# A change to a kernel

A Trainium2 kernel in raw Bass. Each change is traced through the code before it is run; then its result is given, and at the end why.

## The inputs

From the reference program:

~~~python
D_MODEL = 1024
BATCH = 1
SEQ = 512
DEPTH = 2
CHUNK = 64
HEAD_DIM = 64
CONV_WIDTH = 4
ROPE_THETA = 10000.0
EPS = 1e-6
N_BRANCH = 4
LRU_WIDTH = D_MODEL
LRU_BLOCKS = D_MODEL // HEAD_DIM
LRU_BLOCK = LRU_WIDTH // LRU_BLOCKS
LRU_C = 8.0
SSD_WIDTH = D_MODEL
SSD_HEAD_DIM = 64
SSD_HEADS = SSD_WIDTH // SSD_HEAD_DIM
SSD_GROUPS = 2
SSD_STATE = 128
SSD_CONV_CH = SSD_WIDTH + 2 * SSD_GROUPS * SSD_STATE
SWA_HEADS = D_MODEL // HEAD_DIM
SWA_KV_HEADS = 4
SWA_WIDTH = SWA_HEADS * HEAD_DIM
SWA_KV_WIDTH = SWA_KV_HEADS * HEAD_DIM
WINDOW = 128
WINDOW_CHUNKS = WINDOW // CHUNK
DIFF_HEADS = D_MODEL // (2 * HEAD_DIM)
DIFF_WIDTH = DIFF_HEADS * 2 * HEAD_DIM
Q_BLOCK = 128
IN_SIZES = (LRU_WIDTH, LRU_WIDTH,
            SSD_WIDTH, SSD_CONV_CH, SSD_HEADS,
            SWA_WIDTH, SWA_KV_WIDTH, SWA_KV_WIDTH, SWA_WIDTH,
            DIFF_WIDTH, DIFF_WIDTH, DIFF_WIDTH, DIFF_WIDTH,
            N_BRANCH * D_MODEL)
D_IN = sum(IN_SIZES)
~~~

The reference program's inputs, by name, type and shape:

~~~text
x: float32 [1, 512, 1024]
pre_norm_g: float32 [2, 1024]
w_in: float32 [2, 1024, 15376]
b_merge: float32 [2, 4096]
lru_conv_w: float32 [2, 4, 1024]
lru_conv_b: float32 [2, 1024]
lru_w_r: float32 [2, 16, 64, 64]
lru_b_r: float32 [2, 1024]
lru_w_i: float32 [2, 16, 64, 64]
lru_b_i: float32 [2, 1024]
lru_lambda: float32 [2, 1024]
ssd_conv_w: float32 [2, 4, 1536]
ssd_conv_b: float32 [2, 1536]
ssd_dt_bias: float32 [2, 16]
ssd_a_log: float32 [2, 16]
ssd_d: float32 [2, 16]
ssd_norm_g: float32 [2, 1024]
swa_sinks: float32 [2, 16]
diff_lq1: float32 [2, 64]
diff_lk1: float32 [2, 64]
diff_lq2: float32 [2, 64]
diff_lk2: float32 [2, 64]
diff_norm_g: float32 [2, 128]
w_branch: float32 [2, 4, 1024, 1024]
w_out: float32 [2, 1024, 1024]
post_norm_g: float32 [2, 1024]
~~~

## The kernel

This version passes the check below. Parts that the changes do not touch are left out, as marked.

~~~python
import math
from contextlib import ExitStack
import numpy as np
import concourse.bass as bass
from concourse import mybir
F32 = mybir.dt.float32
F16 = mybir.dt.float16
BF16 = mybir.dt.bfloat16
ACT = mybir.ActivationFunctionType
ALU = mybir.AluOpType
AX = mybir.AxisListType.X
P = 128
D = 1024
S = 512
L = 2
KT = D // P
ST = S // P
HD = 64
# ... lines 19 to 31 left out
PANELS = []
# ... lines 33 to 54 left out
SLOT = {(k, i): p for p, (k, i, _, _) in enumerate(PANELS)}
# ... lines 56 to 62 left out
SSD_SLOT = [16, 17, 18, 19, 21, 22, 23, 24]
SSD_END = {20: 0, 25: 1}
TURN_OF = {SLOT[("conv", _i)] + (2 if _i == 8 else 1): _i for _i in (8, 0, 2, 4, 6)}
SWA0 = SLOT[("qc", 0)] + 3
DIFF0 = SLOT[("qd", 0)] + 5
DIFF_END = {DIFF0 + 4 * h + 4: h for h in range(4)}
CONV_SLOTS = [p for p in range(NP) if PANELS[p][0] in ("xa", "conv")]
GATES_AT = 2
SCAN_SLOT = {(SLOT[("vc", 0)] if _j == 3 else SLOT[("ga", _j)] + 2): _j for _j in range(4)}
# ... lines 72 to 89 stand in the diff
}
ENTERED_BY_PARTS = {"xn_T", "h_hi", "h_lo"}
def at(name, n, layer):
    return (layer - (name in ENTERED_BY_PARTS)) * PER_LAYER[name] + n
# ... lines 94 to 120 left out
def gate_uses(tile):
    return sum(PANELS[t // 2][0] in ("ga", "z", "gc", "gd") for t in range(tile + 1))
def conv_tiles(p):
# ... lines 124 to 130 stand in the diff
def program(nc, x, w_in, w_branch, w_out, w_r, w_i, cols_a, cols_b, rows, post_g, consts, out):
    ctx = ExitStack()
    with ctx:
        def sb(name, shape, dt=F32):
            return ctx.enter_context(nc.sbuf_tensor(name, shape, dt))
        xres = sb("xres", [P, ST, D])
        hT = sb("hT", [P, 2, KT, S], F16)
        M = sb("M", [P, 8, S])
        ys = sb("ys", [P, 2, 4096])
        X = sb("X", [P, 11264])
        Y = sb("Y", [P, 8416])
        stage = sb("stage", [P, NS, KT, PW])
        wsp = sb("wsp", [P, NB, 2, KT, PW], F16)
        G = sb("G", [P, 2, S])
        T = sb("T", [P, 1024])
        K = sb("K", [P, K_KEPT])
        rowp = sb("rowp", [P, R_N])
# ... lines 148 to 161 stand in the diff
        Y_HI = [half(0, 0), half(1, 0)]
        Y_LO = [half(0, 1), half(1, 1)]
        cbuf, rbuf, wbuf, abuf = (M[:, 2 * i:2 * i + 2, :] for i in range(4))
        lru_mem = ys[:, 1, :].rearrange("p (t s) -> p t s", s=S)
        vbuf, gbuf, hbuf = (lru_mem[:, 2 * i:2 * i + 2, :] for i in range(3))
        BT = X[:, 0:1024].rearrange("p (g s) -> p g s", g=2)
        CT = X[:, 1024:2048].rearrange("p (g s) -> p g s", g=2)
        Bseq = X[:, 2048:3072].rearrange("p (c n) -> p c n", c=ST)
# ... lines 170 to 186 left out
        kC, kloC = stacked(Y[:, 0:1024]), stacked(Y[:, 1024:2048])
        vC = Y[:, 2048:3072].rearrange("p (c n) -> p c n", c=ST)
        vE = Y[:, 7168:8192].rearrange("p (c n) -> p c n", c=ST)
        qC = [Y[:, 3072 + 1024 * b:4096 + 1024 * b].bitcast(F16).rearrange("p (u c t n) -> p t u c n", u=2, c=8, t=2) for b in range(2)]
        qC_chunks = [Y[:, 3072 + 1024 * b:4096 + 1024 * b].bitcast(F16).rearrange("p (u c n) -> p u c n", u=2, c=8) for b in range(2)]
        gC = [Y[:, 5120 + 1024 * b:6144 + 1024 * b].rearrange("p (u s) -> p u s", u=2) for b in range(2)]
# ... lines 193 to 199 stand in the diff
        dtv, dta, cs, ecs, dend, cdec = (Y[:, 7296 + 64 * i:7360 + 64 * i].rearrange("p (c j) -> p c j", c=ST) for i in range(6))
# ... lines 201 to 207 stand in the diff
        dO = Y[:, 4096:5120].rearrange("p (n e) -> p n e", n=8)
        dy = Y[:, 5120:6144].rearrange("p (u s) -> p u s", u=2)
        dsq = Y[:, 8192:8320].bitcast(BF16).rearrange("p (e n) -> p e n", e=2)
        pg = Y[:, 0:1024]
        Mseq = M[:, :, :].rearrange("p a b -> p (a b)").rearrange("p (s n) -> p s n", s=ST)
        rowsA, rowsB = X[0:A_N, 8192:8192 + P], X[0:B_N, 8192 + P:8192 + 2 * P]
        wo = X[:, 0:8192].bitcast(F16).rearrange("p (h k n) -> p h k n", h=2, k=KT)
# ... lines 215 to 235 left out
        names = ["cols_in", "first_in", "step_in", "second_in", "rows_in", "first_turned", "first_cols", "first_hi",
                 "first_lo", "first_par", "xn_ready", "stored", "wbd_zero", "wbd_in", "post_in", "load0", "load1",
                 "hi_done", "lo_done", "tile_done", "act_free", "dve_free", "gate_ready", "act_chain", "dve_chain",
                 "pool_chain", "xn_T", "h_hi", "h_lo", "dt_raw", "sp_in", "sp_exp", "dta_ready", "cs_done",
                 "cs_ready", "dec_ready", "lru_par", "conv_first", "lru_gates", "lru_a", "lru_v", "lru_w", "lru_a2",
                 "lru_vv", "lru_ww", "lru_beta", "lru_bw", "lru_y", "y_hi", "y_lo", "conv_tanh", "conv_silu",
                 "xt_done", "xt_read", "rope_dma", "rope_sin", "rope_done", "rope_hi", "rope_lo", "rope_stack",
                 "ssd_tri", "ssd_x", "ssd_g", "ssd_exp", "ssd_mt", "ssd_y", "ssd_read", "ssd_out", "ssd_st",
# ... lines 244 to 252 stand in the diff
            if p < OUT0:
                return wsp[:, p % NB, h]
            return wo[:, h, :, PW * (p - OUT0):PW * (p - OUT0) + PW]
# ... lines 256 to 322 left out
        def turned_lo(dve, layer, last):
            for k in range(KT):
                dve.wait_ge(s["h_hi"], at("h_hi", KT * last + k + 1, layer))
                tokens = late if last else early
                dve.scalar_tensor_tensor(out=hT[:, 1, k, tokens], in0=turned_at(k, last), scalar=colA[:, A_G + k:A_G + k + 1],
                                         in1=hT[:, 0, k, tokens], op0=ALU.mult, op1=ALU.subtract).then_inc(s["h_lo"], 1)
# ... lines 329 to 331 left out
        def _(sp):
# ... lines 333 to 340 left out
            sp.dma_start(Y[:, 0:K_N - K_KEPT], consts[:, K_KEPT:K_N]).then_inc(s["masks_in"], 16)
            sp.dma_start(K[:, K_COS:K_KEPT], consts[:, K_COS:K_KEPT]).then_inc(s["tables_in"], 16)
            def one_layer(layer, nxt):
# ... lines 344 to 349 left out
                sp.wait_ge(s["wbd_zero"], at("wbd_zero", 1, layer))
                for r, w in enumerate((w_r, w_i)):
                    for o in range(2):
# ... lines 353 to 360 stand in the diff
                        sp.wait_ge(s["rope_lo"], at("rope_lo", 2 * rope_index(p - 4) + 2, layer))
                        for t, (own, other) in enumerate(((slice(0, HD), slice(HD, P)), (slice(HD, P), slice(0, HD)))):
                            if kind == "kc":
# ... lines 364 to 383 left out
                else:
# ... lines 385 to 388 left out
                    sp.wait_ge(s["stored"], 32 * ST)
# ... lines 390 to 392 left out
        def _(pe):
            pe.wait_ge(s["consts_in"], 16)
            start_tensor(pe, 0)
            def one_layer(layer, nxt):
                def mm(o, a, b, start, stop):
                    return pe.matmul(o, a, b, start=start, stop=stop, skip_group_check=True)
                def wait_bank(tile):
                    if tile < 4 and layer > 0:
                        pe.wait_ge(s["dve_free"], at("dve_free", dve_frees(2 * NP - 4 + tile), layer - 1))
                    if tile >= 4:
                        if freed_by_vector(tile - 4):
                            pe.wait_ge(s["dve_free"], at("dve_free", dve_frees(tile - 4), layer))
# ... lines 405 to 431 left out
                def tile_product(p, u):
# ... lines 433 to 439 left out
                    if p - 1 in DIFF_END:
                        pe.wait_ge(s["df_y"], at("df_y", 2 * DIFF_END[p - 1] + u + 1, layer))
# ... lines 442 to 473 left out
                def before(p):
                    if p in SSD_SLOT:
# ... lines 476 to 480 left out
                        if q > 0:
                            pe.wait_ge(s["ssd_read"], at("ssd_read", q, layer))
                            pe.wait_ge(s["ssd_st"], at("ssd_st", q - (q > 3), layer))
                        if q == 4:
# ... lines 485 to 497 stand in the diff
                            pe.wait_ge(s["sw_n"], at("sw_n", n + 1, layer))
                            if n >= 2:
                                pe.wait_ge(s["sw_y"], at("sw_y", n - 1, layer))
# ... lines 501 to 529 left out
                    if DIFF0 <= p < DIFF0 + 16:
                        for e in range(2):
# ... lines 532 to 537 left out
                            if n >= 2:
                                pe.wait_ge(s["df_or"], at("df_or", n - 1, layer))
# ... lines 540 to 545 left out
                            last.then_inc(s["df_s"], 1)
                def between(p):
                    if p == 0:
# ... lines 549 to 555 left out
                        last.then_inc(s["dt_raw"], 1)
                    if p == SUMS_IN:
                        pe.wait_ge(s["lru_v"], at("lru_v", 2, layer))
                        pe.wait_ge(s["lru_w"], at("lru_w", 2, layer))
# ... lines 560 to 566 stand in the diff
                        pe.wait_ge(s["ssd_mt"], at("ssd_mt", q + 1, layer))
                        pe.wait_ge(s["ssd_x"], at("ssd_x", q + 1, layer))
                        for j in range(8):
                            mm(PS[:, 4, HD * j:HD * j + HD], est[:, j, :], xdt[:, j, :], True, True)
                        if c > 0:
                            pe.wait_ge(s["ssd_st"], at("ssd_st", 3 * g + c, layer))
                            last = mm(PS[:, 6, :], CT[:, g, c * P:c * P + P], state.rearrange("p j n -> p (j n)"), True, True)
                        if c < 3:
                            last = mm(PS[:, 5, :], Bseq[:, c, g * P:g * P + P], xw.rearrange("p j n -> p (j n)"), True, True)
                        last.then_inc(s["ssd_out"], 1)
# ... lines 577 to 597 left out
                def gates(p):
                    if p > 0 and PANELS[p - 1][0] == "ga":
                        for u in range(2):
                            t = 2 * PANELS[p - 1][1] + u
                            if t == 0:
                                pe.wait_ge(s["wbd_in"], at("wbd_in", 64, layer))
                                pe.wait_ge(s["dt_raw"], at("dt_raw", 1, layer))
                                pe.wait_ge(s["dta_ready"], at("dta_ready", 1, layer))
                            if t == 2:
                                pe.wait_ge(s["dec_ready"], at("dec_ready", 1, layer))
                            if t >= 2:
                                pe.wait_ge(s["lru_w"], at("lru_w", t - 1, layer))
                                pe.wait_ge(s["lru_v"], at("lru_v", t - 1, layer))
                            pe.wait_ge(s["dve_free"], at("dve_free", dve_frees(2 * SLOT[("xa", t // 2)] + u), layer))
                            mm(PS[:, 4 + 2 * u, :], wbd[:, t, 0, :], cbuf[:, u, :], True, True)
                            mm(PS[:, 5 + 2 * u, :], wbd[:, t, 1, :], cbuf[:, u, :], True, True).then_inc(s["lru_gates"], 1)
                def middle(p):
                    if p in TURN_OF:
                        i = TURN_OF[p]
                        for u in range(2):
                            n = [8, 0, 2, 4, 6].index(i) * 2 + u
                            pe.wait_ge(s["conv_silu"], at("conv_silu", conv_tiles(SLOT[("conv", i)]) - 8 + 1 + u, layer))
# ... lines 620 to 623 left out
                            if p in SSD_SLOT and u == 0:
                                pe.wait_ge(s["ssd_st"], at("ssd_st", SSD_SLOT.index(p) + 1, layer))
# ... lines 626 to 629 left out
                    if p in SSD_END:
                        g = SSD_END[p]
                        pe.wait_ge(s["ssd_norm"], at("ssd_norm", g + 1, layer))
# ... lines 633 to 743 left out
        def _(act):
# ... lines 745 to 766 left out
            def one_layer(layer, nxt):
                def link(ins):
                    chain[0] += 1
                    ins.then_inc(s["act_chain"], 1)
                    act.wait_ge(s["act_chain"], chain[0])
# ... lines 772 to 780 left out
                def evacuate(p, u):
# ... lines 782 to 785 left out
                    if kind in ("ga", "z", "gc", "gd", "mg"):
                        n = gate_writes(tile)
                        if n >= 2:
                            act.wait_ge(s["dve_free"], at("dve_free", dve_frees(gate_user(n - 2)), layer))
# ... lines 790 to 821 left out
                    elif kind == "out":
                        square = 3072 + S * (2 * i + u)
                        act.activation(Y[:, square:square + S], bank, ACT.Square, accum_out=part[:, i, u:u + 1]).then_inc(s["out_sq"], 1)
                def square(g, c):
                    act.wait_ge(s["ssd_y"], at("ssd_y", 4 * g + c + 1, layer))
                    link(act.activation(squares, z[g][:, c, :], ACT.Square, accum_out=gss[:, c:c + 1]))
# ... lines 828 to 838 stand in the diff
                def exponentials(p):
                    if DIFF0 <= p < DIFF0 + 16:
                        for e in range(2):
# ... lines 842 to 844 left out
                            act.activation(dE[:, e, 0, 0:nk], PS[:, 4 + 2 * e, 0:nk], ACT.Exp, bias=dm[:, e, 0:1], accum_out=dsum[:, e, 0:1])
# ... lines 846 to 856 left out
                def before(p):
                    if p in SCAN_SLOT:
                        for u in range(2):
                            t = 2 * SCAN_SLOT[p] + u
                            act.wait_ge(s["lru_y"], at("lru_y", t + 1, layer))
                            copy(Y_HI[0][:, t, :], hbuf[:, u, :]).then_inc(s["y_hi"], 1)
                    if p > 0 and PANELS[p - 1][0] == "ga":
                        j = PANELS[p - 1][1]
                        act.wait_ge(s["lru_par"], at("lru_par", 1, layer))
                        for u in range(2):
                            t = 2 * j + u
                            act.wait_ge(s["lru_gates"], at("lru_gates", t + 1, layer))
# ... lines 869 to 877 left out
                    if p > 0 and PANELS[p - 1][0] == "conv":
                        for u in range(2):
                            n = conv_tiles(p - 1) + u
                            act.wait_ge(s["dve_free"], at("dve_free", dve_frees(2 * (p - 1) + u), layer))
# ... lines 882 to 884 left out
                    if SWA0 <= p < SWA0 + 8:
                        for e in range(2):
# ... lines 887 to 891 left out
                            act.activation(sd[:, e], sd[:, e], ACT.Exp).then_inc(s["sw_e"], 1)
                    if p in DIFF_END:
                        mean = dss[:, DIFF_END[p] % 2]
                        act.wait_ge(s["df_or"], at("df_or", 8 * DIFF_END[p] + 8, layer))
                        act.activation(mean, mean, ACT.Sqrt, scale=1.0 / P, bias=eps).then_inc(s["df_sq"], 1)
                def between(p):
# ... lines 898 to 901 left out
                    if p == 0:
                        act.wait_ge(s["sp_in"], at("sp_in", 1, layer))
                        link(act.activation(ea, rowp[:, R_AL:R_AL + 16], ACT.Exp))
                        act.activation(spw[:, 2, :], spw[:, 1, :], ACT.Exp).then_inc(s["sp_exp"], 1)
# ... lines 906 to 908 left out
                    if p == MIXES_IN:
                        act.wait_ge(s["lam_e"], at("lam_e", 1, layer))
                        act.activation(lsum, lsum, ACT.Exp).then_inc(s["lam_e"], 1)
                    if p == SUMS_IN:
                        act.wait_ge(s["cs_done"], at("cs_done", 1, layer))
                        act.wait_ge(s["cs_ready"], at("cs_ready", 1, layer))
# ... lines 915 to 926 left out
                def middle(p):
                    if p - 1 in DIFF_END:
                        h2 = DIFF_END[p - 1]
                        for u in range(2):
                            act.wait_ge(s["df_y"], at("df_y", 2 * h2 + u + 1, layer))
                            if h2 == 0 and u == 0:
                                act.wait_ge(s["tile_done"], at("tile_done", 2 * (SLOT[("br", 7)] + 1), layer))
# ... lines 934 to 956 left out
                    if DIFF0 <= p < DIFF0 + 16:
                        for e in range(2):
# ... lines 959 to 961 left out
                            if n >= 2:
                                act.wait_ge(s["df_or"], at("df_or", n - 1, layer))
                            act.activation(dsq[:, e], PS[:, 5 + 2 * e, 0:P], ACT.Square, accum_out=dss[:, (n // 8) % 2, n % 8:n % 8 + 1])\
                                .then_inc(s["df_or"], 1)
                def rotated_hi(p):
# ... lines 967 to 970 left out
                    if kind in ("qd", "kd") and i >= 2:
                        act.wait_ge(s["df_s"], at("df_s", 8 * (i - 1), layer))
                    if kind == "qc" and i == 0:
                        act.wait_ge(s["ssd_out"], at("ssd_out", 8, layer))
                    act.wait_ge(s["rope_done"], at("rope_done", rope_index(p - 1) + 1, layer))
                    for t in range(2):
                        copy(dst[HD * t:HD * t + HD, t], by_chunks(kind, rcos[HD * t:HD * t + HD])).then_inc(s["rope_hi"], 1)
                def after(p):
                    if SWA0 < p <= SWA0 + 8:
                        for e in range(2):
# ... lines 981 to 983 left out
                            if n == 0:
                                act.wait_ge(s["tile_done"], at("tile_done", 2 * (SLOT[("br", 3)] + 1), layer))
                            copy(Y_HI[0][:, 2 * j:2 * j + 2, i * P:i * P + P], sy[:, e]).then_inc(s["y_hi"], 1)
                    if PANELS[p][0] == "br" and PANELS[p][1] >= 12:
                        i = PANELS[p][1] - 12
                        for u in range(2):
                            act.wait_ge(s["m_acc"], at("m_acc", 16 + 2 * i + u + 1, layer))
                            if i == 0 and u == 0:
                                act.wait_ge(s["tile_done"], at("tile_done", 2 * (SLOT[("br", 11)] + 1), layer))
                            copy(Y_HI[0][:, 2 * i + u, :], M[:, 2 * i + u, :], 1.0 / P).then_inc(s["m_hi"], 1)
                for p in range(NP):
# ... lines 995 to 1007 left out
                    if p >= OUT0:
# ... lines 1009 to 1011 left out
                        if nxt:
                            act.wait_ge(s["x_new"], at("x_new", q + 1, layer))
                            link(act.activation(ys[:, 1, D * q:D * q + D], xres[:, q, :], ACT.Square, accum_out=nss[:, q:q + 1]))
                            act.activation(nss[:, q:q + 1], nss[:, q:q + 1], ACT.Sqrt, scale=1.0 / D, bias=eps).then_inc(s["pre_ss"], 1)
# ... lines 1016 to 1025 left out
        def _(dve):
# ... lines 1027 to 1038 left out
            for k in range(KT):
                dve.wait_ge(s["whole_hi"], k + 1)
                dve.scalar_tensor_tensor(out=hT[:, 1, k, :], in0=whole_at(k), scalar=colA[:, A_G + k:A_G + k + 1],
                                         in1=hT[:, 0, k, :], op0=ALU.mult, op1=ALU.subtract).then_inc(s["whole_lo"], 1)
            dve.wait_ge(s["first_hi"], at("first_hi", 2, 0))
            low_half(dve, dtws, dtw).then_inc(s["first_lo"], 1)
# ... lines 1045 to 1053 stand in the diff
                    chain[0] += 1
                    ins.then_inc(s["dve_chain"], 1)
                    dve.wait_ge(s["dve_chain"], chain[0])
                def stt(o, a, c, b, op0, op1):
                    return dve.scalar_tensor_tensor(out=o, in0=a, scalar=c, in1=b, op0=op0, op1=op1)
                def tt(o, a, b, op):
                    return dve.tensor_tensor(o, a, b, op)
                def split_lo(n):
                    p = LOADS[n]
                    dve.wait_ge(s["hi_done"], at("hi_done", n, layer))
                    stt(split_part(p, 1), stage[:, n % NS], WS, split_part(p, 0), ALU.mult, ALU.subtract).then_inc(s["lo_done"], 1)
                def convolve(u, bank, taps, col, step):
# ... lines 1066 to 1068 left out
                    stt(cbuf[:, u, 3:S], bank[:, 0:S - 3], taps[:, col:col + 1], cbuf[:, u, 3:S], ALU.mult, ALU.add).then_inc(s["dve_free"], 1)
                def evacuate(p, u):
# ... lines 1071 to 1073 left out
                    if kind in ("ga", "z", "gc", "gd"):
# ... lines 1075 to 1084 left out
                        stt(dst, g, 1.0, b, ALU.add, ALU.mult).then_inc(s["dve_free"], 1)
                    elif kind in ("xa", "conv"):
# ... lines 1087 to 1091 left out
                        dve.wait_ge(s["dve_free"], at("dve_free", dve_frees(tile), layer))
                    elif kind == "br":
# ... lines 1094 to 1102 left out
                        stt(dst, G[:, u], 1.0, bank, ALU.add, ALU.mult).then_inc(s["dve_free"], 1)
# ... lines 1104 to 1129 left out
                def scores_in(p):
# ... lines 1131 to 1142 left out
                    if DIFF0 <= p < DIFF0 + 16:
                        for e in range(2):
                            n = 2 * (p - DIFF0) + e
                            nk = (n % 4 + 1) * P
                            dve.wait_ge(s["df_s"], at("df_s", n + 1, layer))
# ... lines 1148 to 1203 left out
                def local_gated(p):
                    if SWA0 < p <= SWA0 + 8:
                        for e in range(2):
# ... lines 1207 to 1209 left out
                            if n % 4 == 0:
                                dve.wait_ge(s["dve_free"], at("dve_free", dve_frees(2 * SLOT[("gc", j)] + 1), layer))
# ... lines 1212 to 1215 left out
                def scans(p):
                    if p in SCAN_SLOT:
                        for u in range(2):
# ... lines 1219 to 1223 left out
                            stt(hbuf[:, u, :], hbuf[:, u, :], 1.0 / 256, gbuf[:, u, :], ALU.mult, ALU.mult).then_inc(s["lru_y"], 1)
                def between(p):
                    if p == 0:
                        dve.wait_ge(s["rows_in"], at("rows_in", 16, layer))
                        dve.wait_ge(s["dt_raw"], at("dt_raw", 1, layer))
# ... lines 1229 to 1234 left out
                        stt(dta, dtv, -1.0, ea.unsqueeze(1).to_broadcast([P, ST, 16]), ALU.mult, ALU.mult).then_inc(s["dta_ready"], 1)
# ... lines 1236 to 1238 left out
                    if p == MIXES_IN:
                        prod = spw[:, 8:10, :].rearrange("p i n -> p (i n)")[:, 0:128].rearrange("p (i n) -> p i n", i=2)
                        lq = rowp[:, R_LQ:R_LQ + 256].rearrange("p (i t n) -> p i t n", i=2, t=2)
                        dve.wait_ge(s["dta_ready"], at("dta_ready", 1, layer))
# ... lines 1243 to 1249 left out
                        for t in range(2):
                            own = slice(HD * t, HD * t + HD)
                            sinks = rowp[:, R_SINK:R_SINK + 16].rearrange("p (h t) -> p h t", t=2)
                            link(dve.tensor_copy(sinkP[own], sinks[own, :, t]))
                    if p == SUMS_IN:
                        dve.wait_ge(s["cs_done"], at("cs_done", 1, layer))
# ... lines 1256 to 1264 stand in the diff
                        yf = yt.rearrange("p j n -> p (j n)")
                        dve.wait_ge(s["ssd_out"], at("ssd_out", q + 1, layer))
                        if c == 0:
                            dve.tensor_copy(state.rearrange("p j n -> p (j n)"), PS[:, 5, :]).then_inc(s["ssd_st"], 1)
                        elif c < 3:
                            link(tt(state, state, cdec[:, c, 8 * g:8 * g + 8].unsqueeze(2).to_broadcast([P, 8, HD]), ALU.mult))
                            tt(state.rearrange("p j n -> p (j n)"), state.rearrange("p j n -> p (j n)"), PS[:, 5, :], ALU.add)\
                                .then_inc(s["ssd_st"], 1)
# ... lines 1273 to 1275 left out
                        tt(yf, yf, PS[:, 4, :], ALU.add).then_inc(s["ssd_read"], 1)
                        dve.wait_ge(s["ssd_read"], at("ssd_read", q + 1, layer))
                        if c > 0:
                            link(tt(yf, yf, inter[:, :, :].rearrange("p j n -> p (j n)"), ALU.add))
                        tt(z[g][:, c, :], z[g][:, c, :], yf, ALU.mult).then_inc(s["ssd_y"], 1)
                def middle(p):
# ... lines 1282 to 1288 left out
                    if p in DIFF_END:
                        h2 = DIFF_END[p]
                        for u in range(2):
# ... lines 1292 to 1294 left out
                            stt(dy[:, u, :], PS[:, (2 * p + 2 + u) % 4, :], ng2, gD[h2 % 2][:, u, :], ALU.mult, ALU.mult).then_inc(s["df_y"], 1)
                    if not (DIFF0 <= p < DIFF0 + 16 or SWA0 <= p < SWA0 + 8):
                        rotated(p)
                def rotated(p):
                    if p > 0 and PANELS[p - 1][0] in ROTATED:
                        n = rope_index(p - 1)
                        dve.wait_ge(s["rope_sin"], at("rope_sin", n + 1, layer))
                        tt(rcos, rcos, rswap, ALU.add).then_inc(s["rope_done"], 1)
                def head_norm(p):
                    if p in DIFF_END:
                        h2 = DIFF_END[p]
                        dve.wait_ge(s["df_sq"], at("df_sq", h2 + 1, layer))
                        link(dve.reciprocal(drs, dss[:, h2 % 2]))
                        tt(dO, dO, drs.unsqueeze(2).to_broadcast([P, 8, P]), ALU.mult).then_inc(s["df_n"], 1)
# ... lines 1309 to 1315 left out
                for p in range(NP):
# ... lines 1317 to 1336 left out
                    if p >= OUT0:
# ... lines 1338 to 1342 left out
                        def gained(u):
                            half_q = slice(S * u, S * u + S)
                            tt(Mseq[:, q, half_q], PS[:, (2 * p + u) % 4], pg[:, half_q], ALU.mult).then_inc(s["dve_free"], 1)
# ... lines 1346 to 1348 left out
                        tt(ss[:, q:q + 1], part[:, q, 0:1], part[:, q, 1:2], ALU.add).then_inc(s["fin_sum"], 1)
                        gained(1)
                        dve.wait_ge(s["dve_free"], at("dve_free", dve_frees(2 * p + 1), layer))
# ... lines 1352 to 1358 left out
                        if nxt:
                            stt(xres[:, q, :], Mseq[:, q, :], rin[:, q:q + 1], xres[:, q, :], ALU.mult, ALU.add).then_inc(s["x_new"], 1)
                            dve.wait_ge(s["pre_ss"], at("pre_ss", q + 1, layer))
# ... lines 1362 to 1373 left out
        def _(pool):
            def one_layer(layer, nxt):
                def tt(o, a, b, op):
                    return pool.tensor_tensor(o, a, b, op)
                def rope(p):
                    n = rope_index(p)
                    if n == 0:
# ... lines 1381 to 1397 stand in the diff
                    pool.wait_ge(s["rope_hi"], at("rope_hi", 2 * n + 2, layer))
                    if kind in ("qc", "qd"):
                        pool.wait_ge(s["rope_stack"], at("rope_stack", stacked_after(n - 1), layer))
                    hi = {"kc": kC, "qc": qC[i % 2], "qd": qD[i % 2], "kd": kD[i % 2]}[kind]
                    for t in range(2):
                        own = slice(HD * t, HD * t + HD)
                        dst = {"kc": kloC[own, t], "qc": rlo[own], "qd": rlo[own], "kd": kloD[i % 2][own, t]}[kind]
                        tt(by_chunks(kind, dst), by_chunks(kind, rcos[own]), hi[own, t], ALU.subtract).then_inc(s["rope_lo"], 1)
# ... lines 1406 to 1409 left out
                for p in range(NP):
                    if p > 0 and PANELS[p - 1][0] == "ga":
                        j = PANELS[p - 1][1]
                        pool.wait_ge(s["lru_beta"], at("lru_beta", j + 1, layer))
                        for u in range(2):
                            t = 2 * j + u
                            pool.wait_ge(s["lru_ww"], at("lru_ww", t + 1, layer))
                            tt(wbuf[:, u, :], wbuf[:, u, :], vbuf[:, u, :], ALU.mult).then_inc(s["lru_bw"], 1)
                    if p in SSD_SLOT:
                        q = SSD_SLOT.index(p)
                        g, c = divmod(q, 4)
                        if q > 0:
                            pool.wait_ge(s["ssd_out"], at("ssd_out", q, layer))
                            pool.wait_ge(s["ssd_y"], at("ssd_y", q, layer))
                        if c == 0:
                            pool.wait_ge(s["xt_read"], at("xt_read", 6 + 4 * g, layer))
                            pool.wait_ge(s["dec_ready"], at("dec_ready", 1, layer))
                            pool.wait_ge(s["dta_ready"], at("dta_ready", 1, layer))
                        xv = xs[g][:, c, :].rearrange("p (j n) -> p j n", j=8)
                        def head(v):
                            return v.unsqueeze(2).to_broadcast([P, 8, HD])
                        hs = slice(8 * g, 8 * g + 8)
                        tt(xdt, xv, head(dtv[:, c, hs]), ALU.mult).then_inc(s["pool_chain"], 1)
                        tt(yt, xv, head(rowp[:, R_D + 8 * g:R_D + 8 * g + 8]), ALU.mult)
# ... lines 1434 to 1442 stand in the diff
                    if p in SCAN_SLOT:
                        for u in range(2):
                            t = 2 * SCAN_SLOT[p] + u
                            pool.wait_ge(s["y_hi"], at("y_hi", t + 1, layer))
                            tt(Y_LO[0][:, t, :], hbuf[:, u, :], Y_HI[0][:, t, :], ALU.subtract).then_inc(s["y_lo"], 1)
                    if p == SWA0 - 1:
                        pool.wait_ge(s["ssd_T"], at("ssd_T", 8, layer))
                        pool.wait_ge(s["act_free"], at("act_free", act_frees(2 * SLOT[("vc", 0)] + 1), layer))
                        pool.tensor_copy(vE[0:HD], vC[0:HD]).then_inc(s["sw_vE"], 1)
                        pool.wait_ge(s["sw_vE"], at("sw_vE", 1, layer))
                        pool.tensor_copy(vE[HD:P, 1:ST], vC[HD:P, 0:ST - 1]).then_inc(s["sw_vE"], 1)
                        pool.wait_ge(s["sw_vE"], at("sw_vE", 2, layer))
                        pool.tensor_copy(vE[HD:P, 0], vC[HD:P, 0]).then_inc(s["sw_vE"], 1)
                        pool.wait_ge(s["sw_vE"], at("sw_vE", 3, layer))
                    if SWA0 < p <= SWA0 + 8:
                        for e in range(2):
# ... lines 1459 to 1461 left out
                            tt(Y_LO[0][:, 2 * j:2 * j + 2, i * P:i * P + P], sy[:, e], Y_HI[0][:, 2 * j:2 * j + 2, i * P:i * P + P],
                               ALU.subtract).then_inc(s["y_lo"], 1)
                    if p - 1 in DIFF_END:
                        h2 = DIFF_END[p - 1]
                        for u in range(2):
                            pool.wait_ge(s["y_hi"], at("y_hi", 24 + 2 * h2 + u + 1, layer))
                            tt(Y_LO[1][:, 2 * h2 + u, :], dy[:, u, :], Y_HI[1][:, 2 * h2 + u, :], ALU.subtract).then_inc(s["y_lo"], 1)
                    if PANELS[p][0] == "br" and PANELS[p][1] >= 4:
                        i = PANELS[p][1]
                        for u in range(2):
                            pool.wait_ge(s["dve_free"], at("dve_free", dve_frees(2 * p + u), layer))
                            t = 2 * (i % 4) + u
                            tt(M[:, t, :], M[:, t, :], T[:, S * u:S * u + S], ALU.add).then_inc(s["m_acc"], 1)
# ... lines 1475 to 1479 left out
def by_chunks(kind, v):
    return v.rearrange("p u (c n) -> p u c n", n=HD) if kind == "qc" else v
def rope_index(p):
    return sum(PANELS[q][0] in ROTATED for q in range(p))
def shape_constants():
    k = np.zeros((P, K_N), np.float32)
# ... lines 1486 to 1492 stand in the diff
    k[:, K_COS:K_COS + S] = np.cos(ang)
    k[:, K_SIN:K_SIN + S] = np.sin(ang) * np.where(i % HD < 32, -1, 1)[:, None]
    for b in (0, HD):
        k[b, K_ML:K_ML + HD] = 1
        k[b + 1, K_ML + HD:K_ML + P] = 1
        k[b, K_MR:K_MR + HD] = NEG
        k[b, K_MR + 192:K_MR + 256] = NEG
# ... lines 1500 to 1525 left out
~~~

## The check

Each version is built for the chip and then run in the instruction-level simulator with its race detector on. The run must end, and the outputs must be finite and agree with the reference within bounds. A version can fail by a data race, a semaphore race, a deadlock, NaN or inf, wrong values, a read of memory that it has not written, or a refusal by the build. The simulator fills memory that was never written with NaN and refuses most reads of bytes that still belong to an earlier tile.

## Change 1, to the kernel above

~~~diff
--- before.py
+++ after.py
@@ -72,18 +72,21 @@
 LOCAL_OUT_AT = 8
 HEADS_AT = 14
 SUMS_IN = SLOT[("ga", 1)]
+ROWS_OUT_AT = SUMS_IN + 5
+ROWS_IN_AT = {SLOT[("vc", 0)] + 1: 0, SLOT[("vc", 0)] + 3: 1}
+ROWS_IN_AT.update({SSD_SLOT[_q] + 3: _q + 2 for _q in range(6)})
 MIXES_IN = SLOT[("ga", 2)]
 PER_LAYER = {
     "act_free": 68, "cols_in": 32, "conv_first": 20, "conv_silu": 12, "conv_tanh": 12, "cs_done": 1, "cs_ready": 1,
     "dec_ready": 1, "df_T": 32, "df_Tr": 32, "df_a": 32, "df_e": 32, "df_m": 32, "df_n": 4, "df_nT": 8, "df_o": 32,
-    "df_or": 32, "df_s": 32, "df_sq": 4, "df_y": 8, "dt_raw": 1, "dta16_ready": 1, "dta_ready": 1, "dve_free": 92,
+    "df_or": 32, "df_s": 32, "df_sq": 4, "df_y": 8, "dt_raw": 1, "cs_rows": 1, "rows_out": 16, "seg_in0": 64, "seg_in1": 64, "dta_ready": 1, "dve_free": 92,
     "fin_ss": 4, "fin_sum": 4, "first_cols": 2, "first_hi": 2, "first_in": 16, "first_lo": 2, "first_par": 3,
     "first_turned": 1, "gate_ready": 32, "h_hi": 16, "h_lo": 16, "hi_done": 79, "lam_e": 2, "lo_done": 79,
     "load0": 624, "lru_a2": 8, "lru_beta": 4, "lru_bw": 8, "lru_gates": 8, "lru_par": 1, "lru_v": 8, "lru_vv": 8,
     "lru_w": 8, "lru_ww": 8, "lru_y": 8, "m_acc": 24, "m_hi": 8, "m_lo": 8, "out_sq": 8, "pool_chain": 8,
     "post_in": 16, "pre_ss": 4, "rope_dma": 832, "rope_done": 13, "rope_hi": 26, "rope_lo": 26, "rope_sin": 13,
     "rope_stack": 576, "rows_in": 16, "second_in": 16, "sp_exp": 1, "sp_in": 1, "ssd_T": 8, "ssd_exp": 8, "ssd_g": 8,
-    "ssd_mt": 8, "ssd_norm": 2, "ssd_out": 8, "ssd_read": 8, "ssd_ss": 2, "ssd_st": 6, "ssd_tri": 16, "ssd_x": 8,
+    "ssd_mt": 8, "ssd_norm": 2, "ssd_out": 8, "ssd_read": 8, "ssd_ss": 2, "ssd_st": 6, "ssd_tri": 8, "ssd_min": 8, "ssd_x": 8,
     "ssd_y": 8, "step_in": 16, "sw_T": 16, "sw_Ta": 16, "sw_e": 16, "sw_m": 16, "sw_n": 16, "sw_o": 16, "sw_s": 16,
     "sw_vE": 3, "sw_y": 16, "tile_done": 160, "wbd_in": 64, "wbd_zero": 1, "x_new": 4, "xn_T": 16, "xn_ready": 4,
     "xt_done": 10, "xt_read": 10, "y_hi": 32, "y_lo": 32, "yb_hi": 8, "yb_lo": 8,
@@ -124,7 +127,7 @@
     return 2 * sum(q < p for q in CONV_SLOTS)
 K_ID, K_TRI, K_ONES, K_COS, K_SIN = 0, 128, 256, 384, 896
 K_KEPT = 1408
-K_STRICT, K_ML, K_MR, K_N = 1408, 1536, 1664, 1920
+K_ML, K_MR, K_N = 1408, 1536, 1792
 A_G, A_BM, A_CW, A_CB, A_BR, A_BI, A_LAM, A_N = 0, 8, 40, 72, 80, 88, 96, 104
 B_CW, B_CB, B_NG, B_DG, B_N = 0, 48, 60, 68, 69
 R_DTB, R_AL, R_D, R_SINK, R_LQ, R_LI, R_N = 0, 16, 32, 48, 64, 320, 322
@@ -148,14 +151,13 @@
         colA = sb("colA", [P, A_N])
         halfA = sb("halfA", [P, A_N])
         masks = sb("masks", [P, 3 * P], BF16)
-        tris = sb("tris", [P, 2 * P], F16)
         colB = sb("colB", [P, B_N])
         small = sb("small", [P, 141])
         taps = sb("taps", [P, 80])
+        sums = nc.dram_tensor("sums", (L, HD, P), F32, kind="Internal").ap()
         PS = ctx.enter_context(nc.psum_tensor("PS", [P, 8, 512], F32))
         ident, tri, ones = (K[:, a:a + P] for a in (K_ID, K_TRI, K_ONES))
         maskQ, maskK = masks[:, 0:P], masks[:, P:3 * P]
-        strict16, tri16 = tris[:, 0:P], tris[:, P:2 * P]
         cosT, sinT = K[:, K_COS:K_COS + S], K[:, K_SIN:K_SIN + S]
         def half(b, part):
             return ys[:, b, 2048 * part:2048 * part + 2048].bitcast(F16).rearrange("p (t s) -> p t s", s=S)
@@ -193,7 +195,7 @@
         wbd = Y[:, 3072:5120].rearrange("p (t r n) -> p t r n", t=8, r=2)
         dtw = Y[:, 2048:2176].rearrange("p (k n) -> p k n", k=KT)
         dtws = Y[:, 2176:2304].bitcast(F16).rearrange("p (h k n) -> p h k n", h=2, k=KT)
-        dtri = Y[:, 3072:4096].bitcast(F16).rearrange("p (h j l) -> p h j l", h=2, j=8)
+        seg = [Y[:, 3072:4096].rearrange("p (j l) -> p j l", j=8), M[:, 6:8, :].rearrange("p u (j l) -> p (u j) l", j=4)]
         est = Y[:, 4096:5120].rearrange("p (j l) -> p j l", j=8)
         xdt, xw, state, yt = (Y[:, 5120 + 512 * i:5632 + 512 * i].rearrange("p (j n) -> p j n", j=8) for i in range(4))
         gm = Y[:, 7168:7296]
@@ -201,7 +203,7 @@
         spw = Y[:, 7680:8400].rearrange("p (i n) -> p i n", n=72)
         ea = Y[:, 8400:8416]
         inter = Y[:, 7680:8192].rearrange("p (j n) -> p j n", j=8)
-        dta16 = cs.rearrange("p c j -> p (c j)").bitcast(F16).rearrange("p (h c j) -> p h c j", h=2, c=ST)
+        csT = Y[0:HD, 7680:7808]
         dE = Y[:, 0:2048].rearrange("p (e t n) -> p e t n", e=2, t=2)
         dA = Y[:, 2048:3072].rearrange("p (e n) -> p e n", e=2)
         dPT = Y[:, 3072:4096].rearrange("p (e n) -> p e n", e=2)
@@ -244,9 +246,10 @@
                  "ssd_ss", "ssd_norm", "ssd_T", "yb_hi", "yb_lo", "sw_vE", "sw_s", "sw_m", "sw_e", "sw_n", "sw_T",
                  "sw_Ta", "sw_o", "sw_y", "lam_e", "df_s", "df_m", "df_e", "df_a", "df_T", "df_Tr", "df_o", "df_or",
                  "df_sq", "df_n", "df_nT", "df_y", "m_acc", "m_hi", "m_lo", "out_sq", "fin_sum", "fin_ss", "x_new",
-                 "pre_ss", "dta16_ready"]
+                 "pre_ss", "cs_rows", "rows_out", "seg_in0", "seg_in1", "ssd_min"]
         s = {n: ctx.enter_context(nc.semaphore(n)) for n in kept + names}
         load = [s["load0"], s["load1"]]
+        seg_in = [s["seg_in0"], s["seg_in1"]]
         x_in = [s["x_in0"], s["x_in1"], s["x_in2"], s["x_in3"]]
         early, late = slice(0, 3 * P), slice(3 * P, S)
         def split_part(p, h):
@@ -353,8 +356,24 @@
                         sp.dma_start(wbd[HD * o:HD * o + HD, :, r, HD * o:HD * o + HD],
                                      w[layer:layer + 1].rearrange("a (t o) i j -> o i (a t) j", o=2)[o])\
                             .then_inc(s["wbd_in"], 16)
+                def load_rows_of_sums(q):
+                    g, c = divmod(q, 4)
+                    if q == 0:
+                        sp.wait_ge(s["rows_out"], at("rows_out", 16, layer))
+                        sp.wait_ge(s["lru_gates"], at("lru_gates", 8, layer))
+                    if q == 1:
+                        sp.wait_ge(s["lru_y"], at("lru_y", 8, layer))
+                    if q >= 2:
+                        sp.wait_ge(s["ssd_exp"], at("ssd_exp", q - 1, layer))
+                    row = 16 * c + 8 * g
+                    sp.dma_start(seg[q % 2], sums[layer:layer + 1, row:row + 8, :].to_broadcast([P, 8, P])).then_inc(seg_in[q % 2], 16)
                 for p in range(2, NP):
                     load_panel(p)
+                    if p == ROWS_OUT_AT:
+                        sp.wait_ge(s["cs_rows"], at("cs_rows", 1, layer))
+                        sp.dma_start(sums[layer], csT).then_inc(s["rows_out"], 16)
+                    if p in ROWS_IN_AT:
+                        load_rows_of_sums(ROWS_IN_AT[p])
                     if p >= 4 and PANELS[p - 4][0] in ROTATED:
                         kind, i = PANELS[p - 4][0:2]
                         sp.wait_ge(s["rope_hi"], at("rope_hi", 2 * rope_index(p - 4) + 2, layer))
@@ -485,13 +504,7 @@
                             pe.wait_ge(s["yb_hi"], at("yb_hi", 4, layer))
                             pe.wait_ge(s["yb_lo"], at("yb_lo", 4, layer))
                         pe.wait_ge(s["xt_read"], at("xt_read", transposed_before(p), layer))
-                        mm(PS[:, 4, 0:P], BT[:, g, c * P:c * P + P], CT[:, g, c * P:c * P + P], True, True)
-                        pe.wait_ge(s["ssd_tri"], at("ssd_tri", 2 * q + 2, layer))
-                        for h in range(2):
-                            for part16 in range(2):
-                                last = mm(PS[:, 5 + h, :], strict16, dtri[:, part16, 4 * h:4 * h + 4, :].rearrange("p j l -> p (j l)"),
-                                          part16 == 0, part16 == 1)
-                        last.then_inc(s["ssd_g"], 1)
+                        mm(PS[:, 4, 0:P], BT[:, g, c * P:c * P + P], CT[:, g, c * P:c * P + P], True, True).then_inc(s["ssd_g"], 1)
                     if SWA0 < p <= SWA0 + 8:
                         for e in range(2):
                             n = 2 * (p - 1 - SWA0) + e
@@ -560,7 +573,8 @@
                         pe.wait_ge(s["dta_ready"], at("dta_ready", 1, layer))
                         d = dta.rearrange("p c j -> p (c j)")
                         mm(PS[:, 5, 0:64], tri, d, True, True)
-                        mm(PS[:, 6, 0:64], ones, d, True, True).then_inc(s["cs_done"], 1)
+                        mm(PS[:, 6, 0:64], ones, d, True, True)
+                        mm(PS[0:HD, 7, 0:P], d, tri, True, True).then_inc(s["cs_done"], 1)
                     if p in SSD_SLOT:
                         q = SSD_SLOT.index(p)
                         g, c = divmod(q, 4)
@@ -828,11 +842,10 @@
                 def decays(p):
                     if p in SSD_SLOT:
                         q = SSD_SLOT.index(p)
-                        act.wait_ge(s["ssd_g"], at("ssd_g", q + 1, layer))
+                        act.wait_ge(s["ssd_tri"], at("ssd_tri", q + 1, layer))
                         if q > 0:
                             act.wait_ge(s["ssd_out"], at("ssd_out", q, layer))
-                        act.activation(est.rearrange("p j l -> p (j l)"), PS[:, 5:7, :].rearrange("p b n -> p (b n)"), ACT.Exp)\
-                            .then_inc(s["ssd_exp"], 1)
+                        act.activation(est, seg[q % 2], ACT.Exp).then_inc(s["ssd_exp"], 1)
                     if p in SSD_END:
                         square(SSD_END[p], ST - 1)
                         act.activation(gss, gss, ACT.Sqrt, scale=1.0 / (512 * P * P), bias=eps).then_inc(s["ssd_ss"], 1)
@@ -1045,9 +1058,7 @@
             second_vector(dve, 0)
             dve.wait_ge(s["masks_in"], 16)
             dve.wait_ge(s["consts_in"], 16)
-            dve.tensor_copy(strict16, Y[:, 0:P])
-            dve.tensor_copy(masks[:, :], Y[:, P:4 * P])
-            dve.tensor_copy(tri16, tri).then_inc(s["tables_cast"], 1)
+            dve.tensor_copy(masks[:, :], Y[:, 0:3 * P]).then_inc(s["tables_cast"], 1)
             chain = [0]
             def one_layer(layer, nxt):
                 def link(ins):
@@ -1256,9 +1267,7 @@
                         link(dve.tensor_copy(cs.rearrange("p c j -> p (c j)"), PS[:, 5, 0:64]))
                         tt(dend.rearrange("p c j -> p (c j)"), PS[:, 6, 0:64], cs.rearrange("p c j -> p (c j)"), ALU.subtract)\
                             .then_inc(s["cs_ready"], 1)
-                        dve.wait_ge(s["cs_ready"], at("cs_ready", 1, layer))
-                        link(dve.tensor_copy(dta16[:, 0], dta))
-                        tt(dta16[:, 1], dta, dta16[:, 0], ALU.subtract).then_inc(s["dta16_ready"], 1)
+                        dve.tensor_copy(csT, PS[0:HD, 7, 0:P]).then_inc(s["cs_rows"], 1)
                     if p in SSD_SLOT:
                         q = SSD_SLOT.index(p)
                         g, c = divmod(q, 4)
@@ -1381,17 +1390,15 @@
                         pool.wait_ge(s["tables_in"], 16)
                     pool.wait_ge(s["rope_dma"], at("rope_dma", 64 * (n + 1), layer))
                     tt(rswap, rswap, sinT.unsqueeze(1).to_broadcast([P, 2, S]), ALU.mult).then_inc(s["rope_sin"], 1)
-                def triangle(q):
+                def segments(q):
                     g, c = divmod(q, 4)
+                    here = cs[:, c, 8 * g:8 * g + 8].unsqueeze(2).to_broadcast([P, 8, P])
                     if q == 0:
-                        pool.wait_ge(s["dta16_ready"], at("dta16_ready", 1, layer))
-                        pool.wait_ge(s["lru_gates"], at("lru_gates", 8, layer))
-                    else:
-                        pool.wait_ge(s["ssd_g"], at("ssd_g", q, layer))
-                    for part16 in range(2):
-                        tt(dtri[:, part16], tri16.unsqueeze(1).to_broadcast([P, 8, P]),
-                           dta16[:, part16, c, 8 * g:8 * g + 8].unsqueeze(2).to_broadcast([P, 8, P]), ALU.mult)\
-                            .then_inc(s["ssd_tri"], 1)
+                        pool.wait_ge(s["cs_ready"], at("cs_ready", 1, layer))
+                    pool.wait_ge(seg_in[q % 2], at("seg_in0", 16 * (q // 2 + 1), layer))
+                    tt(seg[q % 2], seg[q % 2], here, ALU.min).then_inc(s["ssd_min"], 1)
+                    pool.wait_ge(s["ssd_min"], at("ssd_min", q + 1, layer))
+                    tt(seg[q % 2], seg[q % 2], here, ALU.subtract).then_inc(s["ssd_tri"], 1)
                 def rotated_lo(p):
                     kind, i = PANELS[p][0:2]
                     n = rope_index(p)
@@ -1434,9 +1441,9 @@
                         pool.wait_ge(s["pool_chain"], at("pool_chain", q + 1, layer))
                         tt(xw, xdt, head(dend[:, c, hs]), ALU.mult).then_inc(s["ssd_x"], 1)
                         if q < 7:
-                            triangle(q + 1)
+                            segments(q + 1)
                     if p + 1 == SSD_SLOT[0]:
-                        triangle(0)
+                        segments(0)
                     if p > 0 and PANELS[p - 1][0] in ROTATED:
                         rope(p - 1)
                         rotated_lo(p - 1)
@@ -1486,7 +1493,6 @@
     i = np.arange(P)
     k[:, K_ID:K_ID + P] = np.eye(P)
     k[:, K_TRI:K_TRI + P] = i[:, None] <= i[None, :]
-    k[:, K_STRICT:K_STRICT + P] = i[:, None] > i[None, :]
     k[:, K_ONES:K_ONES + P] = 1
     inv = (1.0 / (np.float32(10000.0) ** (np.arange(0, HD, 2, dtype=np.float32) / HD))).astype(np.float32)
     ang = (np.arange(S, dtype=np.float32)[None, :] * inv[i % 32][:, None]).astype(np.float32)
~~~

### Trace

1. Hunks in order.
 - Constants: `ROWS_OUT_AT`, `ROWS_IN_AT`; counts for `cs_rows` 1, `rows_out` 16, `seg_in0/1` 64, `ssd_tri` 8, `ssd_min` 8; `dta16_ready` goes.
 - `K_STRICT` goes, `K_N` is 1792.
 - `tris` goes; DRAM `sums` [2,64,128] comes.
 - `dtri` becomes `seg`: Y 3072:4096 and M[:, 6:8]. `dta16` becomes `csT`, Y[0:64, 7680:7808].
 - Semaphore names.
 - SP: one store of `csT`, eight broadcast loads.
 - PE: the strict-triangle products into banks 5 and 6 go; a product into bank 7 comes at `SUMS_IN`.
 - ACT: Exp reads `seg`.
 - DVE: mask cast; `csT` copy from bank 7.
 - Pool: `triangle` becomes `segments`.
 - `shape_constants` loses the strict mask.

2. Arithmetic. `mm(PS[0:HD, 7, 0:P], d, tri)` has K=128, 64 stationary columns and N=128, so row 16c+j holds cs over l, all fp32. SP takes `row = 16 * c + 8 * g`, 8 rows: q=0 rows 0..7, q=5 (g=1, c=1) rows 24..31, q=7 rows 56..63. Pool forms min(cs_l, cs_s) − cs_s. As dta is not positive, l≥s keeps cs_l − cs_s and l<s gives 0, so Exp gives 1 there. The removed strict product also gave 0 in that half. The values agree, and no exponent is positive beyond rounding.

3. Do masks and constants still line up? `consts[:, K_KEPT:K_N]` is 384 columns, ML 128 then MR 256; the cast reads `Y[:, 0:3 * P]`, the same 384. `maskQ` and `maskK` slice 0:128 and 128:384. Aligned.

4. Is `cs` intact for Pool? It lies at Y 7424:7488 and `dta16` no longer overwrites it. The copy is a `link`, then `cs_ready` is incremented; Pool waits for `cs_ready`. Ordered.

5. `csT` overlaps `spw` rows 0 and 1 (7680:7824) and `inter` (7680:8192). The printed softplus reader, ACT's `spw[:, 1, :]` Exp, signals `sp_exp` for work before `dta_ready`; the cs products at `SUMS_IN` wait for `dta_ready`. `prod` starts at 7680+576=8256, outside. `inter` matters first at q=1, after `rows_out`, `seg_in`, `ssd_tri` and the Exp chain have passed. These bytes close.

6. `seg` counts. Pool q=0 waits 16 on seg_in0, q=1 waits 16 on seg_in1, q=2 waits 32 on seg_in0, q=7 waits 64 on seg_in1; layer 1 adds 64. A load into the same half waits for `ssd_exp` at q−1, which means the Exp of q−2 is complete, hence only one load per semaphore is in flight. `ssd_min` 1..8 separates the two in-place Pool operations; `ssd_tri` q+1 releases the Exp.

7. First writes of `seg`. Half 0 overlaps `wbd` 3072:5120; SP waits for `lru_gates` 8, and `est` inherits that through `seg_in` and `ssd_tri`. Half 1 is `abuf`; SP waits for `lru_y` 8, after the scans. Do later M writers collide? Branch products write M after the LRU branch; the slot of `br` 3 is in left-out lines, so this stays undecided.

8. Deadlock? Loads sit at SP slots 19, 20, 21, 22, 24, 25 for q=2..7, and the Exps that need them are at 18, 19, 21, 22, 23, 24. SP must be one panel ahead at most, and each load waits for an Exp two chunks back. The store at `SUMS_IN + 5` waits for work at `SUMS_IN`. The slot of `vc` and the load-ahead depth are left out; the printed lines form no cycle.

9. Removed PE waits. `before` loses `ssd_tri`; banks 5 and 6 are now first written in `between`, behind `ssd_mt` q+1 and `ssd_x` q+1, with `ssd_st` already waited for. Bank 4 keeps `ssd_read`. Nothing else depended on the removed wait.

10. Bank 7. Before the new product, PE waits for `lru_v` 2 and `lru_w` 2, so the readers of t=0,1 are done; the write side closes. The new reader is `dve.tensor_copy(csT, PS[0:HD, 7, 0:P]).then_inc(s["cs_rows"], 1)`, placed after `cs_ready` is incremented. Who next writes bank 7? In slot ga1+1, `gates` with t=3, u=1 writes `mm(PS[:, 5 + 2 * u, :], ...)`, which is bank 7 on all partitions.

11. Which waits stand before that write? For t=2: `dec_ready` 1, `lru_w` 1, `lru_v` 1 and `dve_free` for xa tile 1, u=0. For t=3: `lru_w` 2, `lru_v` 2 (already met in step 10) and `dve_free` for xa tile 1, u=1. Could `dec_ready` cover the copy? ACT waits at `SUMS_IN` for `cs_done` and `cs_ready`; both precede the copy's completion, so `dec_ready` covers banks 5 and 6 only. Could `dve_free` cover it? `cbuf` must hold xa 1 before ga 1's gates, and xa 1 belongs to an earlier slot than `between(SUMS_IN)`, so that count is older than the copy.

12. `cs_rows` is waited for by SP alone, and its store signals `rows_out`, waited for much later. `wait_bank` in slot ga1+1 looks back four tiles, to the panel before ga1, again older. The remaining possible order is `lo_done` of panel ga1+1, if DVE splits it after the copy and PE consumes it before `gates`; those calls are left out. The Trainium skill's PSUM page says any two of TensorE, ScalarE and VectorE on one bank and quadrant at once raise a collision; quadrants 0 and 1 are shared here.

13. Build rules: Pool touches only SBUF; PSUM is read by DVE; DMA uses SBUF and DRAM. `K` and `tris` changes free space.

14. Weighing: arithmetic, counts and `seg` reuse hold. The one unclosed access is DVE's bank 7 read against the t=3 gate product, with no ordering in the printed lines. A data race there is the likeliest failure; an incidental `lo_done` order could still save it.

Verdict before the run: it fails with a data race (chance of passing: 43 in 100).

### Result

The version was refused by the build.

~~~text
AssertionError: tensor_tensor on nc.gpsimd: min with in0 dt.float32, in1 dt.float32 and out dt.float32 has no Pool-engine datapath: with a floating-point out the Pool engine runs only pow, or add, subtract and mult on floating-point inputs (neuron-cc: NCC_IBIR766 "the Pool engine only supports pow/add/subtract/mult for float TensorTensor", or NCC_IXCG966 / NCC_IXCG083 when in0 is a 32- or 64-bit integer); use nc.vector.tensor_tensor
  line 1483, in _: one_layer(layer, layer + 1 if layer + 1 < L else None)
  line 1446, in one_layer: segments(0)
  line 1399, in segments: tt(seg[q % 2], seg[q % 2], here, ALU.min).then_inc(s["ssd_min"], 1)
  line 1386, in tt: return pool.tensor_tensor(o, a, b, op)
~~~

## Trying a fix

The build refuses `segments(0)`: `tt(seg[q % 2], seg[q % 2], here, ALU.min)` is a Pool `min` with float32 inputs and output, and Pool has only pow, add, subtract and mult there. The change put this clamp on Pool; the `triangle` it replaced only multiplied. All eight chunks share the line, and the following subtract is legal.

The repair must still keep every exponent at or below zero. Since min(a, b) − b equals −max(b − a, 0), Pool can form `here` − `seg`, and ACT can apply Relu, then Exp with scale −1. Moving the clamp to DVE, as the message suggests, would need another handoff within Pool's chain. ACT already waits for `ssd_tri` and has `link` to order its two steps. `ssd_min` then has no user and goes.

~~~diff
--- before.py
+++ after.py
@@ -87,5 +87,5 @@
     "post_in": 16, "pre_ss": 4, "rope_dma": 832, "rope_done": 13, "rope_hi": 26, "rope_lo": 26, "rope_sin": 13,
     "rope_stack": 576, "rows_in": 16, "second_in": 16, "sp_exp": 1, "sp_in": 1, "ssd_T": 8, "ssd_exp": 8, "ssd_g": 8,
-    "ssd_mt": 8, "ssd_norm": 2, "ssd_out": 8, "ssd_read": 8, "ssd_ss": 2, "ssd_st": 6, "ssd_tri": 8, "ssd_min": 8, "ssd_x": 8,
+    "ssd_mt": 8, "ssd_norm": 2, "ssd_out": 8, "ssd_read": 8, "ssd_ss": 2, "ssd_st": 6, "ssd_tri": 8, "ssd_x": 8,
     "ssd_y": 8, "step_in": 16, "sw_T": 16, "sw_Ta": 16, "sw_e": 16, "sw_m": 16, "sw_n": 16, "sw_o": 16, "sw_s": 16,
     "sw_vE": 3, "sw_y": 16, "tile_done": 160, "wbd_in": 64, "wbd_zero": 1, "x_new": 4, "xn_T": 16, "xn_ready": 4,
@@ -247,5 +247,5 @@
                  "sw_Ta", "sw_o", "sw_y", "lam_e", "df_s", "df_m", "df_e", "df_a", "df_T", "df_Tr", "df_o", "df_or",
                  "df_sq", "df_n", "df_nT", "df_y", "m_acc", "m_hi", "m_lo", "out_sq", "fin_sum", "fin_ss", "x_new",
-                 "pre_ss", "cs_rows", "rows_out", "seg_in0", "seg_in1", "ssd_min"]
+                 "pre_ss", "cs_rows", "rows_out", "seg_in0", "seg_in1"]
         s = {n: ctx.enter_context(nc.semaphore(n)) for n in kept + names}
         load = [s["load0"], s["load1"]]
@@ -846,5 +846,6 @@
                         if q > 0:
                             act.wait_ge(s["ssd_out"], at("ssd_out", q, layer))
-                        act.activation(est, seg[q % 2], ACT.Exp).then_inc(s["ssd_exp"], 1)
+                        link(act.activation(est, seg[q % 2], ACT.Relu))
+                        act.activation(est, est, ACT.Exp, scale=-1.0).then_inc(s["ssd_exp"], 1)
                     if p in SSD_END:
                         square(SSD_END[p], ST - 1)
@@ -1397,7 +1398,5 @@
                         pool.wait_ge(s["cs_ready"], at("cs_ready", 1, layer))
                     pool.wait_ge(seg_in[q % 2], at("seg_in0", 16 * (q // 2 + 1), layer))
-                    tt(seg[q % 2], seg[q % 2], here, ALU.min).then_inc(s["ssd_min"], 1)
-                    pool.wait_ge(s["ssd_min"], at("ssd_min", q + 1, layer))
-                    tt(seg[q % 2], seg[q % 2], here, ALU.subtract).then_inc(s["ssd_tri"], 1)
+                    tt(seg[q % 2], here, seg[q % 2], ALU.subtract).then_inc(s["ssd_tri"], 1)
                 def rotated_lo(p):
                     kind, i = PANELS[p][0:2]
~~~

Pool keeps only a float subtract, so this refusal goes. Relu gives cs_s − cs_l for l ≥ s and 0 elsewhere; the negated Exp gives the intended factors. `link` orders Relu before Exp, the `ssd_out` wait still precedes the first write to `est`, and `ssd_exp` still follows the last read of `seg`. No buffer is added. The bank 7 hazard of trace steps 10 to 12 remains and is the main risk; the reuse of `M[:, 6:8]` is another. Chance of passing: 54 in 100.

The patched version failed with a data race.

~~~text
PsumBankConflict: PSUM bank conflict (core 0): PE WRITE(PS) and the earlier DVE READ(PS) both use PSUM bank 7, partitions 0-31, and nothing orders them: the earlier instruction is DVE instruction #76 and engine PE is only synchronized with DVE instructions through #75. Two engines may not access one 2048-byte PSUM bank within the same 32-partition quadrant at the same time, reads included and whether or not their bytes overlap (here partitions 0-63 on DVE and 0-127 on PE): the bank is one single-ported RAM per partition and the hardware does not arbitrate. On trn2 the NEFF runs to completion and NRT reports TRAINIUM_NC_ERROR_TYPE_PSUM_COLLISION (NRT_EXEC_COMPLETED_WITH_ERR, code 1004), a colliding read can return corrupted data and a colliding Activation or DVE write is mostly dropped; measured for every pairing of a PE write, an Activation read or write and a DVE read or write in one block, clean across quadrants and across banks. Order the two with a semaphore wait, or put them on different banks. (neuron-cc's scheduler fences such pairs, in a pass concourse does not run; Tile seri
~~~

### A second try, on top of the first

The first fault is gone: the build accepted the kernel and the run reached a fault it hid, the one of trace steps 10 to 12. In the message, the DVE read, instruction #76 on partitions 0-63 of bank 7, fits the `csT` copy from `PS[0:HD, 7, 0:P]` that the change added. The PE write on partitions 0-127 fits the t=3 gate product into `PS[:, 5 + 2 * u, :]`. PE's knowledge ends at #75, likely the `dend` subtract behind `cs_ready`, which `dec_ready` carries; the copy comes straight after it. The message's tail is cut.

PE must wait for the copy before t=3. `cs_rows` already signals it, so a wait beside `dec_ready` suffices; this covers all of bank 7's quadrants and adds no count.

~~~diff
--- before.py
+++ after.py
@@ -620,4 +620,5 @@
                             if t == 2:
                                 pe.wait_ge(s["dec_ready"], at("dec_ready", 1, layer))
+                                pe.wait_ge(s["cs_rows"], at("cs_rows", 1, layer))
                             if t >= 2:
                                 pe.wait_ge(s["lru_w"], at("lru_w", t - 1, layer))
~~~

The wait orders the t=3 product after the copy that raises `cs_rows`. It cannot close a cycle: the copy needs only `cs_done`, which PE raised at `SUMS_IN`, and DVE reaches it directly after the work that `dec_ready` already requires. `cs_rows` rises once per layer, as counted. What remains unproved is the later part: the loads into `seg`, chiefly `M[:, 6:8]` against the branch products in left-out lines, and the load order on SP. Chance of passing: 69 in 100.

The patched version passed the check.

The run confirms that the two tries together pass the check; the patched version was not run on a chip. The patch cures both faults: the clamp moves from Pool to ACT, and PE waits for the bank 7 copy. It gives up Pool as the place of the clamp. At t=2 the wait also holds the products into banks 4 and 5, though t=3 alone needs it. The #75 reading was a guess, marked "likely". The lines that raise `dec_ready` are left out, so that it carries `cs_ready` to PE is inferred, and the second try's argument against a cycle rests on that too.

## Why change 1 failed

The build's own rule decides the refusal: an operation needs a datapath on its engine for its dtypes, and Pool's `tensor_tensor` has no float `min`. Before the change, `triangle` used `mult` alone.

The hidden fault follows the PSUM page: two engines on one bank and quadrant need an order, reads included. Before the change `SUMS_IN` used banks 5 and 6, whose printed DVE readers come before `cs_ready`, which `dec_ready` is inferred to carry; bank 7 had no such reader.

On a chip. The build refuses this version, so no program exists and nothing reaches a chip.

The trace in hindsight. Step 13 went wrong. It wrote "Pool touches only SBUF" and closed the build rules on operand memory, without asking whether `ALU.min` is an operation Pool's `tensor_tensor` has. Step 2 took min as mere arithmetic. The printed kernel gave a warning, not proof: every printed Pool `tensor_tensor` before the change uses `mult`, `add` or `subtract`.

Steps 10 to 12 found a real race, and the run after the first try reported it; the incidental `lo_done` order that steps 12 and 14 left open did not save it. Ranking it first was still wrong for this version, since a refusal comes before any run.

Step 8 counted SP's slots correctly but left the load-ahead depth open. Its "one panel ahead at most" counts from the Exps alone: Pool's `segments(q + 1)` waits for the load already in the slot of chunk q, so for q=2 Pool waits in slot 17 for a load in SP slot 19, two panels ahead. Step 13's claim that `K` frees space was false: `K` is `[P, K_KEPT]`, and `K_KEPT` stays 1408. Removing `tris` does free 512 bytes per partition.

To carry over. When a change gives a Pool `tensor_tensor` an operation or operand dtypes that the kernel has not used there, check the operation against that engine and the dtypes as well as the memory of the operands; a floating-point `min` is refused. A refusal can hide a race, so a new PSUM reader still needs an order against the accesses of other engines to the same bank and quadrant, reads included.
